# A change to a kernel

A Trainium2 kernel in raw Bass. Each change is traced through the code before it is run; then its result is given, and at the end why.

## The inputs

From the reference program:

~~~python
D_MODEL = 1024
BATCH = 1
SEQ = 256
DEPTH = 2
DEC_BATCH = 1
DEC_SEQ = 32
PAST_LEN = 512
CHUNK = 64
HEAD_DIM = 64
A_HEADS = 4
IDX_HEADS = 8
IDX_DIM = 32
TOPK_MAX = 256
B_GROUPS = 4
B_CHUNK = 128
C_HEADS = 4
D_HEADS = 4
BRANCH_WIDTH = 4 * HEAD_DIM
N_BRANCH = 4
D_FF = 2816
CONV_W = 3
Q_BLOCK = 128
ROPE_THETA = 10000.0
EPS = 1e-6
F_BIAS_INIT = 2.0
IN_SIZES = (A_HEADS * HEAD_DIM, A_HEADS * HEAD_DIM, A_HEADS * HEAD_DIM,
            IDX_HEADS * IDX_DIM, IDX_DIM, IDX_HEADS,
            B_GROUPS * HEAD_DIM, B_GROUPS * HEAD_DIM,
            C_HEADS * HEAD_DIM, C_HEADS * HEAD_DIM, C_HEADS * HEAD_DIM, C_HEADS,
            D_HEADS * HEAD_DIM, D_HEADS * HEAD_DIM, D_HEADS * HEAD_DIM)
IN_COLS = sum(IN_SIZES)
kernel_name = 'hybrid_streaming_encoder_step'
~~~

The reference program's inputs, by name, type and shape:

~~~text
x_prompt: float32 [1, 256, 1024]
x_sample: float32 [1, 32, 1024]
cache_a_k: float32 [2, 1, 512, 4, 64]
cache_a_v: float32 [2, 1, 512, 4, 64]
cache_a_kidx: float32 [2, 1, 512, 32]
cache_c_k: float32 [2, 1, 512, 4, 64]
cache_c_v: float32 [2, 1, 512, 4, 64]
cache_c_logf: float32 [2, 1, 512, 4]
cache_d_k: float32 [2, 1, 512, 4, 64]
cache_d_v: float32 [2, 1, 512, 4, 64]
state_ffn_conv: float32 [2, 1, 2, 5632]
c_prompt: float32 [1, 1024]
c_sample: float32 [1, 1024]
norm1_g: float32 [2, 1024]
norm2_g: float32 [2, 1024]
w_mod: float32 [2, 1024, 6144]
b_mod: float32 [2, 6144]
w_in: float32 [2, 1024, 3116]
f_bias: float32 [2, 4]
lnv_g: float32 [2, 256]
lnv_b: float32 [2, 256]
w_spatial: float32 [2, 4, 128, 128]
b_spatial: float32 [2, 4, 128]
w_branch: float32 [2, 4, 256, 1024]
w_gate: float32 [2, 1024, 4096]
b_gate: float32 [2, 4096]
w_out: float32 [2, 1024, 1024]
w_up: float32 [2, 1024, 5632]
w_conv: float32 [2, 3, 5632]
b_conv: float32 [2, 5632]
w_down: float32 [2, 2816, 1024]
final_g: float32 [1024]
~~~

## The kernel

This version passes the check below. Parts that the changes do not touch are left out, as marked.

~~~python
from contextlib import ExitStack
import concourse.bass as bass
from concourse import mybir
F32 = mybir.dt.float32
F32R = mybir.dt.float32r
ALU = mybir.AluOpType
ACT = mybir.ActivationFunctionType
X = mybir.AxisListType.X
P = 128
DM = 1024
DEPTH = 2
TP, TS = 256, 32
T = TP + TS
PAST = 512
HD = 64
NH = 4
# ... lines 17 to 19 left out
KT = DM // P
FT = FF // P
# ... lines 22 to 36 left out
PIECE = 1024
# ... lines 38 to 42 left out
Q_IN, Q_GATE, Q_BRANCH, Q_OUT, Q_UP = 0, 26, 58, 66, 74
Q_DOWN = Q_UP + 2 * FT
# ... lines 45 to 47 left out
UP_CHUNKS = ((0, 2), (2, 5), (5, 8))
# ... lines 49 to 78 left out
def piece_at(slot):
    return slot if slot < NIN else CHUNK0[gate_no(slot - NIN)] // KT
# ... lines 81 to 96 left out
NSPLIT = Q_DOWN + KT * 3
NPIECE = NMOD + NSPLIT
RING = 4
AHEAD = 3
# ... lines 101 to 123 left out
CC = T + 2
GAP = 2 + TP
UPB, SILB, PRODB = 0, 4, 6
def encoder(nc, x_fm, mod_first, mod_vecs, c_fm, stream, vecs, consts, final_g, keys_t, vals, kidx_t, logf_past, w_sp_t,
            y_fm, o_proj, o_ki, o_vb, o_logf, o_conv):
    with ExitStack() as ctx:
        top = [0]
        def place(name, shape, dt, at=None):
# ... lines 132 to 135 left out
            off = top[0] if at is None else at
            if at is None:
# ... lines 138 to 143 left out
        whi, _, _ = place("whi", [P, RING, PIECE], F32R)
        wlo, _, _ = place("wlo", [P, RING, PIECE], F32R)
# ... lines 146 to 149 left out
        hh, _, _ = place("hh", [P, KT, CC], F32R)
        hl, _, _ = place("hl", [P, KT, CC], F32R)
        oh, _, _ = place("oh", [P, KT, CC], F32R)
        ol, _, _ = place("ol", [P, KT, CC], F32R)
# ... lines 154 to 163 left out
        fah, _, n = place("fah", [P, FT, CC], F32R, at=proj_at)
        fal, _, n2 = place("fal", [P, FT, CC], F32R, at=proj_at + n)
        hup, _, n3 = place("hup", [P, KT, CC], F32, at=proj_at + n + n2)
# ... lines 167 to 190 left out
        conv, _, _ = place("conv", [P, 4, CC], F32, at=kv_at)
# ... lines 192 to 209 left out
        ps = ctx.enter_context(nc.psum_tensor("ps", [P, 8, 512], F32))
# ... lines 211 to 234 left out
        hi_ready = signal("hi_ready", NSPLIT)
        lo_ready = signal("lo_ready", NSPLIT)
        piece_done = signal("piece_done", NSPLIT + 24)
# ... lines 238 to 244 left out
        x_scaled = signal("x_scaled", 2 * KT)
        h_scaled = signal("h_scaled", 2 * KT)
        hh_ready = signal("hh_ready", 2 * KT)
        hl_ready = signal("hl_ready", 2 * KT)
# ... lines 249 to 312 left out
        convolved = signal("convolved", 2 * FT)
# ... lines 314 to 320 left out
        start_at = {"lo_ready": 1, "piece_done": 1, "tail_stored": 1}
        start_at["squared"] = KT
        start_at["squares_added"] = KT
        start_at.update(mod_read=MOD_A_PAIRS, rows_taken=1, rows_turned=1, mod_ready=1)
        settled = sem("settled")
        def upto(l, signal, k=None):
            n = per_layer[signal.name]
            return l * n + ((n if k is None else k) + start_at.get(signal.name, 0))
        def taken(l, tiles):
            return l * TILES2 + (tiles + 1)
        def slot_for(l, piece):
            return (l * NSPLIT + piece) % RING
# ... lines 333 to 344 left out
        def split_at(n):
            return [q for q in range(AHEAD, Q_OUT + AHEAD) if max(done(q - RING), 0) == n]
        def branch_bank(n):
            return TURN0[n] % 2 if late(TILES[n]) < 0 else BR_BANKS[late(TILES[n]) % len(BR_BANKS)]
        def up_bank(j):
            return SILB + j if j < 2 else UPB + j
# ... lines 351 to 355 left out
        def _(sp):
# ... lines 357 to 366 left out
            for l in range(DEPTH):
                def load(pair, slot):
                    for j in range(2):
                        sp.dma_start(raw[:, slot + j, :], rounds[l, pair, j]).then_inc(raw_loaded[slot + j], 16)
                def load_piece(q):
                    slot = slot_for(l, q)
                    if l or q >= RING:
                        sp.wait_ge(lo_ready, upto(l, lo_ready, q - RING + 1))
                    for tile, a, e, c in parts_of(q):
                        o = raw[:, slot, c * P:(c + e - a) * P]
                        if tile[0] == "branch":
                            w = stream[l, NMOD + NIN + 4 * KT + 2 * BRANCHES[tile[1]] + tile[2] // 4]
                            n = tile[2] % 4 * P
                            sp.dma_start(o.rearrange("p (k n) -> p k n", n=P),
                                         w.rearrange("p (k n) -> p k n", k=2)[:, a:e, n:n + P]).then_inc(raw_loaded[slot], 16)
                        else:
                            w = stream[l, stream_of(q) if tile[0] == "piece" else NMOD + NIN + KT * BRANCHES[tile[1]] + tile[2]]
                            sp.dma_start(o, w[:, a * P:e * P]).then_inc(raw_loaded[slot], 16)
# ... lines 385 to 395 left out
                def split_rounds(a, b, at):
                    with sp.Fori(0, (b - a) // 2) as r:
                        for i in range(2):
                            sp.wait_ge(lo_ready, upto(l, lo_ready, r * 4 + 2 * (a + i) - 2))
                            load(r * 2 + at // 2 + a + i, slot_for(l, 2 * (a + i)))
# ... lines 401 to 448 left out
        def _(pool):
            for s in (*bank_free, lo_ready, piece_done, tail_stored):
                pool.sem_inc(s, 1)
            for l in range(DEPTH):
                def low(slot, q):
                    pool.wait_ge(hi_ready, upto(l, hi_ready, q + 1))
                    nc.gpsimd.tensor_tensor(wlo[:, slot, :], raw[:, slot, :], whi[:, slot, :].bitcast(F32),
                                                  ALU.subtract).then_inc(lo_ready, 1)
                def lows(a, b):
                    n = (b - a) // RING
                    if n:
                        with pool.Fori(0, n) as r:
                            for j in range(RING):
                                low(slot_for(l, a + j), r * RING + (a + j))
                    for q in range(a + n * RING, b):
                        low(slot_for(l, q), q)
                def norm_low(n, a=0, b=KT):
                    high, dst, src, w = (hh, hl, work, T) if n == 1 else (oh, ol, hup, CC)
                    for k in range(a, b):
                        pool.wait_ge(hh_ready, upto(l, hh_ready, (n - 1) * KT + k + 1))
                        nc.gpsimd.tensor_tensor(dst[:, k, 0:w], src[:, k, :], high[:, k, 0:w].bitcast(F32),
                                                ALU.subtract).then_inc(hl_ready, 1)
                def lows_and_norm(q, n, steps):
                    for pieces, a, b in steps:
                        lows(q, q + pieces)
                        q += pieces
                        norm_low(n, a, b)
                        pool.sem_inc(settled, 1)
                    return q
                if l == 0:
                    pool.wait_ge(hl_ready, upto(l, hl_ready, KT))
                    q = Q_IN + 2
                else:
                    q = lows_and_norm(Q_IN + AHEAD, 1, ((3, 0, 1), (1, 1, 4), (1, 4, KT)))
                lows(q, Q_UP + AHEAD)
                q = lows_and_norm(Q_UP + AHEAD, 2, ((2, 0, KT),))
                lows(q, NSPLIT + (AHEAD if l + 1 < DEPTH else 0))
        @block.tensor
        def _(pe):
            mm = nc.tensor.matmul
            ident = cst[:, C_ID:C_ID + P]
            def turn(out, in_):
                k = in_.shape[0]
                return mm(out, in_, ident[0:k, 0:k], start=True, stop=True, is_transpose=True)
            def mod_quad(bank, j, half, pieces):
                for g in range(4):
                    at = 32 * (4 * half + g)
                    i = mm(ps[32 * g:32 * g + 32, bank, :], cpad[:, at + 30 - 2 * j:at + 62 - 2 * j],
                           pieces[g // 2][:, (g % 2) * 512:(g % 2 + 1) * 512], start=(j + half == 0), stop=True,
                           skip_group_check=True)
                i.then_inc(mod_read, 1)
            def mod_turn(bank, blocks, taken_rows):
                pe.wait_ge(rows_taken, taken_rows)
                for m in range(4):
                    i = mm(ps[:, bank, m * 32:m * 32 + 2 * blocks], mod_rows[:, m * P:(m + 1) * P],
                           sel[:, 0:2 * blocks], start=True, stop=True, skip_group_check=True)
                i.then_inc(rows_turned, 1)
            def sum_squares(l, n):
                pe.wait_ge(squares_added, upto(l, squares_added, (n - 1) * KT))
                mm(ps[:, 7, 0:T], cst[:, C_ONE:C_ONE + P], work[:, 0, :], start=True, stop=True).then_inc(sums_ready, 1)
            pe.wait_ge(c_sig, 1)
            for n in range(MOD_A_PAIRS):
                if n == 5:
                    pe.wait_ge(start_loaded, 16 * 2)
# ... lines 513 to 516 left out
            for l in range(DEPTH):
# ... lines 518 to 524 left out
                def product(out, slot, wcols, terms, ready=None, before=0):
                    n = len(terms)
                    for i, (k, high, low) in enumerate(terms):
                        if ready is not None:
                            pe.wait_ge(ready, upto(l, ready, before + i + 1))
                        a, b = k * P * wcols[0] + wcols[1] * P, k * P * wcols[0] + wcols[1] * P + P
                        mm(out, whi[:, slot, a:b], high, start=(i == 0 and wcols[2]), stop=False)
                        mm(out, whi[:, slot, a:b], low, start=False, stop=False)
                        last = mm(out, wlo[:, slot, a:b], high, start=False, stop=(i == n - 1 and wcols[3]))
                    return last
                h_terms = [(k, hh[:, k, 0:T], hl[:, k, 0:T]) for k in range(KT)]
                up_terms = [(k, oh[:, k, :], ol[:, k, :]) for k in range(KT)]
                merged_terms = [(k, oh[:, c, 0:T], ol[:, c, 0:T]) for k, c in enumerate(MERGED_AT)]
                u_terms = {1: [(k, oh[:, k, :], ol[:, k, :]) for k in range(KT)],
                           2: [(k, hh[:, k, :], hl[:, k, :]) for k in range(KT)]}
                def first_tile(out, slot, n):
                    product(out, slot, (1, 0, True, False), u_terms[n][0:4], ul_ready, (n - 2) * KT)
                    sum_squares(l, n)
                    return product(out, slot, (1, 0, False, True), u_terms[n][4:KT], ul_ready, (n - 2) * KT + 4)
                def mixer_tile(n, out, terms, ready=None):
                    for i, (high, low) in enumerate(terms):
                        q, c = divmod(CHUNK0[n] + i, KT)
                        if i == 0 or c == 0:
                            pe.wait_ge(lo_ready, upto(l, lo_ready, q + 1))
                        if ready is not None:
                            pe.wait_ge(ready, upto(l, ready, i + 1))
                        slot, w = slot_for(l, q), slice(c * P, (c + 1) * P)
                        mm(out, whi[:, slot, w], high, start=(i == 0), stop=False)
                        mm(out, whi[:, slot, w], low, start=False, stop=False)
                        last = mm(out, wlo[:, slot, w], high, start=False, stop=(i == len(terms) - 1))
                    last.then_inc(piece_done, 1)
# ... lines 556 to 625 left out
                def d_scores(j):
# ... lines 627 to 629 left out
                    pair = ((2, slice(0, 64)), (3, slice(64, P)))
# ... lines 631 to 653 left out
                def d_values(j):
                    pe.wait_ge(wt_ready, upto(l, wt_ready, 2 * j + 2))
                    pair = [(64 * b, b, slice((2 * j + b) * 64, (2 * j + b + 1) * 64)) for b in range(2)]
# ... lines 657 to 720 left out
                def values(n, u):
# ... lines 722 to 726 left out
                    for j in (u - 1,) if u in (1, 2) else range(2):
                        pair = []
                        for b in range(2):
                            r, h = 64 * b, 2 * j + b
                            pair.append((b, ps[r:r + 64, 6 + j, :], slice(h * 64, (h + 1) * 64), slice(h * TS, (h + 1) * TS)))
# ... lines 732 to 773 left out
                def branch_tile(q):
# ... lines 775 to 786 left out
                    mixer_tile(q, ps[:, branch_bank(q), 0:T],
                               [(oh[:, 2 * i + k, 0:T], ol[:, 2 * i + k, 0:T]) for k in range(2)])
                for q, tile in enumerate(TILES):
# ... lines 790 to 796 left out
                    if l == 0 and t == 0:
                        pe.wait_ge(lo_ready, upto(l, lo_ready, 2))
                        for b in range(2):
                            pe.wait_ge(bank_free[b], taken(l, 0))
                        for k, high, low in h_terms:
                            pe.wait_ge(hl_ready, upto(l, hl_ready, k + 1))
                            for b in range(2):
                                i = product(ps[:, b, 0:T], b, (1, 0, k == 0, k == KT - 1), [(k, high, low)])
                                if k == KT - 1:
                                    i.then_inc(piece_done, 1)
                        continue
                    if l and t < NI:
                        pe.wait_ge(lo_ready, upto(l, lo_ready, q + 1))
                        pe.wait_ge(bank_free[t % 2], taken(l, t // 2))
                        o = ps[:, t % 2, 0:CC]
                        if t == 0:
                            i = first_tile(o, slot_for(l, q), 1)
                        else:
                            i = product(o, slot_for(l, q), (1, 0, True, True), u_terms[1])
                        i.then_inc(piece_done, 1)
                    else:
                        pe.wait_ge(bank_free[TURN0[q] % 2], taken(l, TURN0[q] // 2))
                        mixer_tile(q, ps[:, TURN0[q] % 2, 0:T], [(hh[:, k, 0:T], hl[:, k, 0:T]) for k in range(KT)],
                                   hl_ready if l and t == NI else None)
# ... lines 821 to 889 left out
                        attend(1, t - 42, AQ, AK, AV)
                    for n in range(mod_pairs(l)):
                        if mod_step(n) == t:
                            mod_pair(n)
                    if t == mod_step(MOD_B_PAIRS - 1) + 1:
                        mod_turn(MOD_BANK, MOD_B_PAIRS // 2, upto(l, rows_taken, 1))
                    if t == mod_step(MOD_PAIRS - 1) + 1 and l + 1 < DEPTH:
                        mod_turn(MOD_BANK, MOD_A_PAIRS // 2, upto(l, rows_taken, 2))
                for m in range(KT):
                    t = OUT_TILE + m
                    pe.wait_ge(lo_ready, upto(l, lo_ready, Q_OUT + m + 1))
                    pe.wait_ge(bank_free[t % 2], taken(l, t // 2))
                    product(ps[:, t % 2, 0:T], slot_for(l, Q_OUT + m), (1, 0, True, True), merged_terms,
                            merged_l if m == 0 else None).then_inc(piece_done, 1)
                def up_piece(slot, q, bank, convolved_tiles, ready=None):
                    pe.wait_ge(lo_ready, upto(l, lo_ready, q + 1))
                    if convolved_tiles is not None:
                        pe.wait_ge(convolved, upto(l, convolved, convolved_tiles))
                    product(ps[:, bank, 2:2 + CC], slot, (1, 0, True, True), up_terms, ready, KT).then_inc(piece_done, 1)
                for j in range(NU):
                    pe.wait_ge(lo_ready, upto(l, lo_ready, Q_UP + j + 1))
                    o = ps[:, up_bank(j), 2:2 + CC]
                    if j == 0:
                        pe.wait_ge(pads_ready, upto(l, pads_ready, 1))
                        i = first_tile(o, slot_for(l, Q_UP), 2)
                    else:
# ... lines 916 to 937 stand in the diff
                pe.wait_ge(convolved, upto(l, convolved, 2 * FT - 2))
                pe.sem_inc(settled, 1)
                for m in range(KT):
                    k0 = 0
                    t = DOWN_TILE + m
                    pe.wait_ge(bank_free[t % 2], taken(l, t // 2))
                    for c in range(3):
                        n = 3 * m + c
                        pe.wait_ge(lo_ready, upto(l, lo_ready, Q_DOWN + n + 1))
                        if m == 0:
                            pe.wait_ge(fal_ready, upto(l, fal_ready, k0 + DOWN_SPLIT[c]))
                        terms = [(k, fah[:, k0 + k, :], fal[:, k0 + k, :]) for k in range(DOWN_SPLIT[c])]
                        product(ps[:, t % 2, 0:CC], slot_for(l, Q_DOWN + n), (1, 0, c == 0, c == 2), terms).then_inc(piece_done, 1)
                        k0 += DOWN_SPLIT[c]
            pe.wait_ge(squares_added, upto(DEPTH, squares_added, -1))
            mm(ps[:, 7, 0:T], cst[:, C_ONE:C_ONE + P], work[:, 0, :], start=True, stop=False)
            pe.wait_ge(squared, upto(DEPTH, squared, 0))
            mm(ps[:, 7, 0:T], cst[:, C_ONE:C_ONE + P], work[:, KT - 1, :], start=False, stop=True).then_inc(sums_ready, 1)
        @block.scalar
        def _(act):
            A = nc.scalar.activation
            eps = cst[:, C_EPS:C_EPS + 1]
            def exp_and_log():
                nc.scalar.preload_act_table_set("natural_log_exp_and_others")
            exp_and_log()
            act.wait_ge(c_loaded, 16)
# ... lines 964 to 969 left out
            for l in range(DEPTH):
# ... lines 971 to 974 left out
                def high(q):
                    slot = slot_for(l, q)
                    act.wait_ge(raw_loaded[slot], loaded(l, q))
                    if l or q >= RING:
                        act.wait_ge(piece_done, upto(l, piece_done, done(q - RING)))
                    else:
                        act.wait_ge(piece_done, upto(l, piece_done, 0))
                    A(whi[:, slot, :], raw[:, slot, :], ACT.Copy).then_inc(hi_ready, 1)
                def high_in_loop(r, q, k, step):
                    slot = slot_for(l, q)
                    act.wait_ge(raw_loaded[slot], loaded(l, q, r * (16 * step // RING)))
                    act.wait_ge(piece_done, upto(l, piece_done, r * step + k))
                    A(whi[:, slot, :], raw[:, slot, :], ACT.Copy).then_inc(hi_ready, 1)
                def split_pieces(a, b):
                    for q in range(a, b):
                        if q + AHEAD < NSPLIT + (AHEAD if l + 1 < DEPTH else 0):
                            high(q + AHEAD)
                def u_shift(n):
                    u = oh if n == 1 else hh
# ... lines 994 to 997 left out
                def u_high(n, m):
                    u = oh if n == 1 else hh
# ... lines 1000 to 1006 left out
                def norm_high(n, a, b):
                    h, src, w = (hh, work, T) if n == 1 else (oh, hup, CC)
                    for k in range(a, b):
                        act.wait_ge(h_scaled, upto(l, h_scaled, (n - 1) * KT + k + 1))
                        A(h[:, k, 0:w], src[:, k, :], ACT.Copy).then_inc(hh_ready, 1)
# ... lines 1012 to 1017 left out
                if l == 0:
                    root(1)
                    for q in range(AHEAD):
                        high(q)
                    norm_high(1, 0, KT)
                else:
                    high(AHEAD)
                    root(1)
                    high(AHEAD + 1)
                    for t in range(NI):
                        take_scaled(t)
                        if t + 2 < NI:
                            high(AHEAD + t + 2)
                        norm_high(1, *IN_CHUNKS[t])
                def take_proj(t, bank):
                    act.wait_ge(piece_done, upto(l, piece_done, t + 1))
                    A(proj[:, t, :], ps[:, bank, 0:T], ACT.Copy, scale=cst[:, C_QS + t:C_QS + t + 1]).then_inc(bank_free[bank], 1)
                def take_gate(q, b, m):
                    g, t = KT * b + m, TURN0[q]
                    act.wait_ge(piece_done, upto(l, piece_done, q + 1))
# ... lines 1038 to 1075 left out
                def take_out(j, t):
                    A(oh[:, t, 0:T], ps[:, 6 + j, 0:T], ACT.Copy).then_inc(oh_ready, 1)
# ... lines 1078 to 1127 left out
                def merged_high(m):
                    act.wait_ge(merged, upto(l, merged, m + 1))
                    A(oh[:, MERGED_AT[m], 0:T], ps[:, branch_bank(branch_no(KT * (NB - 1) + m)), 0:T], ACT.Copy).then_inc(merged_h, 1)
                for q, tile in enumerate(TILES):
                    if l == 0 or q >= NI:
                        for p in split_at(q):
                            high(p)
# ... lines 1135 to 1210 left out
                high(Q_OUT + AHEAD)
                act.wait_ge(merged_l, upto(l, merged_l))
                u_shift(2)
                for m in range(KT):
                    square(m, OUT_TILE + m)
                    u_high(2, m)
                    high(Q_OUT + m + 1 + AHEAD)
# ... lines 1218 to 1232 left out
                def up_tile(p, odd, g, r):
                    u = 2 * odd + g
                    at = (lambda base: bass.ds(p + base, 1)) if not isinstance(p, int) else \
                        (lambda base: slice(p + base, p + base + 1))
                    if g == 1 and (r is not None or p >= 2):
                        act.wait_ge(product_ready, upto(l, product_ready, p - 1))
                    if r is None:
                        act.wait_ge(up_shifted, upto(l, up_shifted, 2 * p + g + 1))
                    act.wait_ge(state_in, upto(l, state_in, p * 2 + (g + 1)))
                    bank = up_bank(u) if r is None and p == 0 else UPB + u
                    A(conv[:, u, :], ps[:, bank, 2:2 + CC], ACT.Identity, scale=vec[:, at(V_CONV + 2 * 2 * FT + g * FT)],
                      bias=vec[:, at(V_CB + g * FT)])
                    ends = ps[:, bank:bank + 1, TP:TP + 68].rearrange("p o (s c) -> p o s c", s=2)[:, :, :, 0:2]
                    A(tail[:, at(g * FT)], ends, ACT.Copy).then_inc(tap_ready, 1)
                    if r is not None:
                        q = Q_UP + 2 * odd + 4 + g + RING
                        high_in_loop(r, q, done(q - RING), RING)
                def silu(p, odd):
                    act.wait_ge(convolved, upto(l, convolved, p * 2 + 1))
                    if not isinstance(p, int) or p >= 2:
                        act.wait_ge(product_ready, upto(l, product_ready, p - 1))
                    A(ps[:, SILB + odd, 0:CC], conv[:, 2 * odd, :], ACT.Silu).then_inc(silued, 1)
                def product_high(p, odd):
                    act.wait_ge(product_ready, upto(l, product_ready, p + 1))
                    A(fah[:, bass.ds(p, 1), :] if not isinstance(p, int) else fah[:, p:p + 1, :],
                            ps[:, PRODB + odd:PRODB + odd + 1, 0:CC], ACT.Copy).then_inc(fah_ready, 1)
# ... lines 1259 to 1261 left out
                for j in range(3):
                    shift_up(j)
                    high(Q_UP + RING + j)
                    norm_high(2, *UP_CHUNKS[j])
# ... lines 1266 to 1269 left out
                high(Q_UP + RING + 3)
# ... lines 1271 to 1299 left out
        def _(dve):
# ... lines 1301 to 1308 left out
            V.tensor_tensor(cpad[:].rearrange("p (k n) -> p k n", n=32)[:, 0:KT, 30:32], cs, cmod[:, :, 0:2], ALU.mult).then_inc(c_sig, 1)
            def newton(link, n):
                y, v = rstd[:], ps[:, 7, 0:T]
                link(V.scalar_tensor_tensor(v, v, n * EPS, y, ALU.add, ALU.mult))
                link(V.scalar_tensor_tensor(v, v, -0.5 / n, y, ALU.mult, ALU.mult))
                link(V.scalar_tensor_tensor(y, v, 1.5, y, ALU.add, ALU.mult))
            def add_square(l, n, k):
# ... lines 1316 to 1321 left out
                last = KT - 1 if l < DEPTH else KT - 2
                V.tensor_tensor(work[:, 0, :] if k == last else ps[:, 7, 0:T], ps[:, 7, 0:T], work[:, k, :],
                                ALU.add).then_inc(squares_added, 1)
            def mod_take(bank, pairs_read):
                dve.wait_ge(mod_read, pairs_read)
                V.tensor_copy(mod_rows[:], ps[:, bank, :]).then_inc(rows_taken, 1)
            def mod_add(bank, turned_rows, m0, blocks, at):
                dve.wait_ge(rows_turned, turned_rows)
                for m in range(4):
                    tiles = slice(m0 + m, m0 + 4 * blocks, 4)
                    i = V.tensor_tensor(mod[:, tiles, :],
                                        ps[:, bank, m * 32:m * 32 + 2 * blocks].rearrange("p (j g) -> p j g", g=2),
                                        mvec[:, at + m:at + 4 * blocks:4].unsqueeze(2).broadcast_to([P, blocks, 2]), ALU.add)
                i.then_inc(mod_ready, 1)
            def norm_scale(link, n, scale_at, g_at):
                link(V.tensor_scalar(norm_a[:, n], mod[:, scale_at:scale_at + KT, :], 1.0, None, ALU.add))
                link(V.tensor_tensor(norm_a[:, n], norm_a[:, n], mvec[:, g_at].unsqueeze(2).broadcast_to([P, KT, 2]), ALU.mult))
# ... lines 1339 to 1355 left out
            for k in range(KT):
                V.tensor_tensor(work[:, k, :], x[:, k, :], rstd[:], ALU.mult).then_inc(x_scaled, 1)
            mod_take(0, MOD_A_PAIRS)
            for q in range(2):
                dve.wait_ge(hi_ready, upto(0, hi_ready, q + 1))
                V.tensor_tensor(wlo[:, q, :], raw[:, q, :], whi[:, q, :].bitcast(F32), ALU.subtract).then_inc(lo_ready, 1)
            mod_add(0, 1, 0, MOD_A // 4, 0)
            dve.wait_ge(mod_ready, 1)
            norm_scale(first_link, 0, KT, slice(M_G1, M_G1 + KT))
            count = [0]
            for l in range(DEPTH):
                def in_order(ins, at=0):
                    count[0] += 1
                    ins.then_inc(dve_own, 1)
                    dve.wait_ge(dve_own, count[0] + at)
                def affine(n, k, scaled):
                    for g, (a, b) in enumerate(((0, TP), (TP, T))):
                        o = work[:, k, a:b] if n == 1 else hup[:, k, a + 2 * g:b + 2 * g]
                        i = V.tensor_scalar(o, scaled[:, a:b], norm_a[:, n - 1, k, g:g + 1],
                                            mod[:, 24 * (n - 1) + k, g:g + 1], ALU.mult, ALU.add)
                    i.then_inc(h_scaled, 1)
                def normed(n, a, b):
                    half = [ps[:, bank, 2:2 + T] for bank in (6, 2 if n == 1 else 1)]
                    at = (n - 1) * KT
                    for k in range(a, b + 1):
                        if k < b:
                            if k > 1:
                                dve.wait_ge(h_scaled, upto(l, h_scaled, at + k - 1))
                            V.tensor_tensor(half[k % 2], x[:, k, :], ps[:, 7, 0:T], ALU.mult).then_inc(x_scaled, 1)
                        if k > a:
                            dve.wait_ge(x_scaled, upto(l, x_scaled, at + k))
                            affine(n, k - 1, half[(k - 1) % 2])
                def scale_tile(t, bank, at, scale):
                    dve.wait_ge(piece_done, upto(l, piece_done, done(t)))
                    j = t if t < Q_OUT else t - Q_UP
                    gap = ps[:, bank, at + TP:at + TP + 2]
                    if scale is None:
                        in_order(V.tensor_copy(shifts[:, j, :], gap))
                        st = V_ST + 2 * (j % 2) * FT + j // 2 * 2
                        V.tensor_copy(gap, vec[:, st:st + 2]).then_inc(state_in, 1)
                    else:
                        V.tensor_scalar(shifts[:, j, :], gap, scale, None, ALU.mult)
                    for a, b, c in ((0, TP, at), (TP, T, at + TP + 2)):
                        o = ps[:, bank, c:c + b - a]
                        i = V.tensor_tensor(o, o, rstd[:, a:b], ALU.mult)
                    i.then_inc(in_scaled if t < Q_OUT else up_scaled, 1)
                def add_back(m, tile, gate_at, cols):
                    for g, ((a, b), c) in enumerate(zip(((0, TP), (TP, T)), cols)):
                        i = V.scalar_tensor_tensor(x[:, m, a:b], ps[:, tile % 2, c:c + b - a], mod[:, gate_at + m, g:g + 1],
                                                   x[:, m, a:b], ALU.mult, ALU.add)
                    i.then_inc(bank_free[tile % 2], 1)
                def u_low(n, m, tile):
                    dve.wait_ge(bank_free[tile % 2], taken(l, tile // 2 + 1))
                    if m:
                        dve.wait_ge(ul_ready, upto(l, ul_ready, (2 - n) * KT + m))
                    in_order(V.tensor_copy(ps[:, 6, 0:T], x[:, m, :]))
                    if n == 2:
                        add_square(l, 2, m)
                    else:
                        add_square(l + 1, 1, m)
                    dve.wait_ge(uh_ready, upto(l, uh_ready, (2 - n) * KT + m + 1))
                    uh, ul = (oh, ol) if n == 1 else (hh, hl)
# ... lines 1418 to 1420 left out
                    for g, (a, b, o) in enumerate(((0, TP, 0), (TP, T, TP + 2))):
                        i = V.scalar_tensor_tensor(ul[:, m, o:o + b - a], ps[:, 6, a:b], norm_a[:, n - 1, m, g:g + 1],
                                                   uh[:, m, o:o + b - a].bitcast(F32), ALU.mult, ALU.subtract)
                    i.then_inc(ul_ready, 1)
                def first_low(k):
                    dve.wait_ge(hh_ready, upto(l, hh_ready, k + 1))
                    V.tensor_tensor(hl[:, k, 0:T], work[:, k, :], hh[:, k, 0:T].bitcast(F32), ALU.subtract).then_inc(hl_ready, 1)
                if l == 0:
                    for k in range(KT):
                        dve.wait_ge(x_scaled, upto(l, x_scaled, k + 1))
                        affine(1, k, work[:, k, :])
# ... lines 1432 to 1435 left out
                else:
                    dve.wait_ge(rstd_guess, upto(l, rstd_guess, 1))
                    newton(in_order, DM)
                    for t in range(NI):
# ... lines 1440 to 1442 left out
                        normed(1, *IN_CHUNKS[t])
                def rotate(n):
# ... lines 1445 to 1447 left out
                    V.tensor_tensor(ps[:, b, 0:T], ps[:, b, 0:T], cst[:, sin:sin + T], ALU.mult)
                    in_order(V.tensor_tensor(scr[:, n % 2, :], proj[:, t, :], cst[:, cos:cos + T], ALU.mult))
                    V.tensor_tensor(proj[:, t, :], ps[:, b, 0:T], scr[:, n % 2, :], ALU.add).then_inc(roped, 1)
                parts = ((0, P, P), (P, 2 * P, P), (3 * P, PAST + TS, TS))
                def add_score(n):
# ... lines 1453 to 1458 left out
                    if h == 0:
                        V.tensor_scalar(s, d, w, None, ALU.mult).then_inc(scored, 1)
                    else:
                        dve.wait_ge(scored, upto(l, scored, n))
                        V.scalar_tensor_tensor(s, d, w, s, ALU.mult, ALU.add).then_inc(scored, 1)
                def choose(c, rounds, last=False):
# ... lines 1465 to 1472 left out
                    if last:
                        V.tensor_scalar(s, s, 0.5 * (TAKEN + INADMISSIBLE), MASKED, ALU.is_gt, ALU.mult).then_inc(chosen, 1)
                def take_low(j, t, k):
                    dve.wait_ge(oh_ready, upto(l, oh_ready, k + 1))
                    V.tensor_tensor(ol[:, t, 0:T], ps[:, 6 + j, 0:T], oh[:, t, 0:T].bitcast(F32), ALU.subtract).then_inc(ol_ready, 1)
# ... lines 1478 to 1512 left out
                def normalise(n, c):
# ... lines 1514 to 1517 left out
                    if c < 2:
                        nk = (c + 1) * P
                        in_order(V.reciprocal(small[:, 12:12 + NH], small[:, 8:8 + NH]))
                        i = V.tensor_tensor(probs[:, 0:NH * nk].rearrange("p (b j k) -> p b j k", b=2, j=2), lg4(c),
                                            quad(small[:, 12:12 + NH]).unsqueeze(3).broadcast_to([P, 2, 2, nk]), ALU.mult)
                    else:
                        nk = PAST + TS
                        in_order(V.reciprocal(small[:, 12:13], small[:, 8:9]))
                        i = V.tensor_scalar(probs[:, 0:nk], flat[:, 1024:1024 + nk], small[:, 12:13], None, ALU.mult)
# ... lines 1527 to 1541 left out
                def merged_low(m):
# ... lines 1543 to 1545 left out
                    V.tensor_tensor(ol[:, c, 0:T], y, oh[:, c, 0:T].bitcast(F32), ALU.subtract).then_inc(merged_l, 1)
                def weigh(b, m):
# ... lines 1548 to 1550 left out
                    dve.wait_ge(piece_done, upto(l, piece_done, n + 1))
# ... lines 1552 to 1556 left out
                    if b == 0:
                        V.tensor_tensor(sums_m[:, m, :], y, gb[:, g % GB, :], ALU.mult).then_inc(bank_free[TURN0[n] % 2], 1)
                    else:
                        V.tensor_tensor(y, y, gb[:, g % GB, :], ALU.mult).then_inc(weighted, 1)
# ... lines 1561 to 1586 left out
                for tile in TILES:
# ... lines 1588 to 1606 left out
                    if t == 7:
                        rotate(2)
                        V.tensor_tensor(wsp[:], wsp[:], cst[:, C_SPAT:C_SPAT + P].unsqueeze(1).broadcast_to([P, 4, P]), ALU.mult).then_inc(spatial_masked, 1)
# ... lines 1610 to 1612 left out
                    if t == 11:
                        dve.wait_ge(mean_ready, upto(l, mean_ready))
                        for j in range(2):
                            i = V.scalar_tensor_tensor(proj[:, BV + j, :], ps[:, 7, 0:T], -1.0 / 256, proj[:, BV + j, :], ALU.mult, ALU.add)
                        i.then_inc(centred, 1)
                    if t == 9:
                        dve.wait_ge(w_spread, upto(l, w_spread))
                        w4 = small[:, 48:56].rearrange("p (j h) -> p j h", j=2)
                        in_order(V.tensor_tensor(w4, ps[:, 7, 32:32 + IH].rearrange("p (j h) -> p j h", j=2),
                                                 quarters[:].unsqueeze(1).broadcast_to([P, 2, 4]), ALU.mult))
                        in_order(V.tensor_reduce(small[:, 56:58], w4, X, ALU.add))
                        for j in range(2):
                            i = V.tensor_scalar(w_rows[:, j, :], sel[:], small[:, 56 + j:57 + j], None, ALU.mult)
# ... lines 1626 to 1635 left out
                    if t == 14:
                        dve.wait_ge(b_guess, upto(l, b_guess))
                        newton(in_order, 256)
                        in_order(V.tensor_tensor(proj[:, BV:BV + 2, :], proj[:, BV:BV + 2, :],
                                                 rstd[:].unsqueeze(1).broadcast_to([P, 2, T]), ALU.mult))
                        for j in range(2):
                            i = V.tensor_scalar(proj[:, BV + j, :], proj[:, BV + j, :], vec[:, V_LG + j:V_LG + j + 1],
                                                vec[:, V_LB + j:V_LB + j + 1], ALU.mult, ALU.add)
                        i.then_inc(vb_ready, 1)
                    if t == 15:
# ... lines 1646 to 1649 left out
                        in_order(V.tensor_tensor_scan(fcum[:, 0:TP], ones8(TP), lf[:, 0:TP], 0.0, ALU.mult, ALU.add))
                        in_order(V.tensor_tensor_scan(fcum[:, TP:TP + PAST], ones8(PAST), lfp[:], 0.0, ALU.mult, ALU.add))
                        in_order(V.tensor_tensor_scan(fcum[:, TP + PAST:], ones8(TS), lf[:, TP:T],
                                                      fcum[:, TP + PAST - 1:TP + PAST], ALU.mult, ALU.add))
                    if t == 16:
                        for b in range(2):
                            r = 64 * b
                            V.tensor_scalar(fr8[r:r + 8], fcum[:], cst[0:8, C_FR:C_FR + 1], cst[0:8, C_FR + 1:C_FR + 2], ALU.mult, ALU.add)
                            for j in range(2):
                                h = 2 * j + b
                                x0, x1 = (cst[0:8, C_FL + 2 * h + i:C_FL + 2 * h + i + 1] for i in range(2))
                                V.tensor_scalar(fl8[r:r + 8, j, 0:TP], fcum[:, 0:TP], x0, x1, ALU.mult, ALU.add)
                                i = V.tensor_scalar(fl8[r:r + 8, j, TP:T], fcum[:, TP + PAST:], x0, x1, ALU.mult, ALU.add)
# ... lines 1663 to 1665 left out
                    if t == 19:
                        dve.wait_ge(spatial_ready, upto(l, spatial_ready))
                        for j in range(2):
# ... lines 1669 to 1672 left out
                            V.tensor_tensor(ps[:, 6 + j, 0:T], ps[:, 6 + j, 0:T], proj[:, BU + j, :], ALU.mult).then_inc(b_gated, 1)
# ... lines 1674 to 1714 left out
                    if t == 54:
                        dve.wait_ge(mod_ready, upto(l, mod_ready, 1))
                        norm_scale(in_order, 1, 4 * KT, slice(l * NMV + M_G2, l * NMV + M_G2 + KT))
                    if t == mod_step(MOD_B_PAIRS - 1) + 1:
                        mod_take(MOD_BANK, upto(l, mod_read, MOD_B_PAIRS))
                    if t == mod_step(MOD_B_PAIRS - 1) + 2:
                        mod_add(MOD_BANK, upto(l, rows_turned, 1), MOD_A, MOD_B_PAIRS // 2, l * NMV + MOD_A)
                    if t in last_rounds:
                        choose(2, last_rounds[t], t == 47)
                    if l + 1 < DEPTH:
                        if t == mod_step(MOD_PAIRS - 1) + 1:
                            mod_take(MOD_BANK, upto(l, mod_read, MOD_PAIRS))
                        if t == mod_step(MOD_PAIRS - 1) + 2:
                            mod_add(MOD_BANK, upto(l, rows_turned, 2), 0, MOD_A_PAIRS // 2, (l + 1) * NMV)
                dve.wait_ge(merged_l, upto(l, merged_l))
                V.memset(hup[:, :, TP:TP + 2], 0.0)
                V.memset(ps[:, 2:6, 0:2], 0.0).then_inc(pads_ready, 1)
                for m in range(KT):
                    dve.wait_ge(piece_done, upto(l, piece_done, done(Q_OUT + m)))
                    add_back(m, OUT_TILE + m, 16, (0, TP))
                    u_low(2, m, OUT_TILE + m)
                for b in range(2):
                    dve.wait_ge(bank_free[b], taken(l, DOWN_TILE // 2))
                V.memset(ps[:, 0:2, 0:2], 0.0).then_inc(pads_ready, 1)
                dve.wait_ge(rstd_guess, upto(l, rstd_guess, 2))
                newton(in_order, DM)
                for j in range(3):
                    scale_tile(Q_UP + j, up_bank(j), 2, None)
                    if j == 0:
                        in_order(V.tensor_copy(ps[:, 7, 0:T], rstd[:]))
                    normed(2, *UP_CHUNKS[j])
                def convolve(p, odd, g):
                    u = 2 * odd + g
                    at = (lambda base: bass.ds(p + base, 1)) if not isinstance(p, int) else \
                        (lambda base: slice(p + base, p + base + 1))
                    st = V_ST + 2 * g * FT
                    state = bass.ds(p * 2 + st, 2) if not isinstance(p, int) else slice(p * 2 + st, p * 2 + st + 2)
                    w = [vec[:, at(V_CONV + j * 2 * FT + g * FT)] for j in range(2)]
                    up = ps[:, up_bank(u) if isinstance(p, int) and p == 0 else UPB + u, :]
                    if not isinstance(p, int) or 2 * p + g >= NU:
                        dve.wait_ge(piece_done, upto(l, piece_done, p * 2 + (done(Q_UP) + g)))
                        V.tensor_copy(up[:, GAP:GAP + 2], vec[:, state]).then_inc(state_in, 1)
                    dve.wait_ge(tap_ready, upto(l, tap_ready, p * 2 + (g + 1)))
                    conv_link(V.scalar_tensor_tensor(conv[:, u, :], up[:, 1:1 + CC], w[1], conv[:, u, :], ALU.mult, ALU.add))
                    V.scalar_tensor_tensor(conv[:, u, :], up[:, 0:CC], w[0], conv[:, u, :], ALU.mult, ALU.add).then_inc(convolved, 1)
                def multiply(p, odd):
                    dve.wait_ge(silued, upto(l, silued, p + 1))
                    dve.wait_ge(convolved, upto(l, convolved, p * 2 + 2))
                    V.tensor_tensor(ps[:, PRODB + odd, 0:CC], ps[:, SILB + odd, 0:CC], conv[:, 2 * odd + 1, :], ALU.mult).then_inc(product_ready, 1)
                def product_low(p, odd):
                    dve.wait_ge(fah_ready, upto(l, fah_ready, p + 1))
                    o = (bass.ds(p, 1) if not isinstance(p, int) else slice(p, p + 1))
                    V.tensor_tensor(fal[:, o, :], ps[:, PRODB + odd:PRODB + odd + 1, 0:CC], fah[:, o, :].bitcast(F32), ALU.subtract).then_inc(fal_ready, 1)
                def conv_link(ins):
                    in_order(ins, conv_at[0])
                conv_at = [0]
                def pair(p, odd, first=False):
                    convolve(p, odd, 0)
                    if not first:
                        multiply(p - 1, 1 - odd)
# ... lines 1775 to 1777 left out
                scale_tile(Q_UP + 3, up_bank(3), 2, None)
# ... lines 1779 to 1791 left out
                if l + 1 < DEPTH:
                    dve.wait_ge(mod_ready, upto(l, mod_ready, 2))
                    norm_scale(in_order, 0, KT, slice((l + 1) * NMV + M_G1, (l + 1) * NMV + M_G1 + KT))
                for m in range(KT):
                    dve.wait_ge(piece_done, upto(l, piece_done, done(Q_DOWN + 3 * m + 2)))
# ... lines 1797 to 1808 left out
            for k in range(0, KT, 2):
                V.tensor_tensor(work[:, k:k + 2, :], x[:, k:k + 2, :], rstd[:].unsqueeze(1).broadcast_to([P, 2, T]),
                                ALU.mult).then_inc(y_ready, 1)
# ... lines 1812 to 1814 left out
def _constants(np):
# ... lines 1816 to 1818 left out
    for at, width in ((C_PA, HD), (C_PI, IDX)):
        half = width // 2
        partner = j // width * width + (j % width + half) % width
# ... lines 1822 to 1832 left out
    for width, cos_at, sin_at in ((HD, C_COSA, C_SINA), (IDX, C_COSI, C_SINI)):
        half = width // 2
        inv = np.float32(10000.0) ** (-np.arange(half, dtype=np.float32) / np.float32(half))
        ang = inv[np.arange(P) % half][:, None] * pos[None, :]
        c[:, cos_at:cos_at + T] = np.cos(ang)
        c[:, sin_at:sin_at + T] = np.sin(ang) * np.where(np.arange(P) % width < half, -1, 1)[:, None]
# ... lines 1839 to 1849 left out
def _layout(np, a):
# ... lines 1851 to 1869 left out
    for l in range(DEPTH):
# ... lines 1871 to 1881 left out
        s[Q_OUT:Q_UP] = tiles_of(a["w_out"][l])
        s[Q_UP:Q_DOWN].reshape(FT, 2, P, PIECE)[:, 0] = tiles_of(a["w_up"][l][:, :FF])
        s[Q_UP:Q_DOWN].reshape(FT, 2, P, PIECE)[:, 1] = tiles_of(a["w_up"][l][:, FF:])
# ... lines 1885 to 1912 left out
def kernel(**inputs):
# ... lines 1914 to 1923 left out
    rows = r["o_proj"].transpose(1, 0, 4, 3, 2).reshape(6, DEPTH, T, NH, HD)
# ... lines 1925 to 1929 left out
    ak, av, ck, cv, dk, dv = (split(rows[i]) for i in range(6))
    return (np.ascontiguousarray(y[None, :TP]), np.ascontiguousarray(y[None, TP:]), *ak, *av, *ki, vb, *ck, *cv, *lf, *dk, *dv,
            np.ascontiguousarray(conv[:, :, 0:2]), np.ascontiguousarray(conv[:, :, 2:4]))
~~~

## The check

Each version is built for the chip and then run in the instruction-level simulator with its race detector on. The run must end, and the outputs must be finite and agree with the reference within bounds. A version can fail by a data race, a semaphore race, a deadlock, NaN or inf, wrong values, a read of memory that it has not written, or a refusal by the build. The simulator fills memory that was never written with NaN and refuses most reads of bytes that still belong to an earlier tile.

## Change 1, to the kernel above

~~~diff
--- before.py
+++ after.py
@@ -916,22 +916,33 @@
                         i = product(o, slot_for(l, Q_UP + j), (1, 0, True, True), u_terms[2])
                     i.then_inc(piece_done, 1)
                 pe.wait_ge(pads_ready, upto(l, pads_ready, 2))
-                def up_highs_first(slot, q, bank, convolved_tiles, ready=None):
-                    o = ps[:, bank, 2:2 + CC]
-                    pe.wait_ge(hi_ready, upto(l, hi_ready, q + 1))
-                    if convolved_tiles is not None:
-                        pe.wait_ge(convolved, upto(l, convolved, convolved_tiles))
-                    for k, high, low in up_terms:
+                def high_passes(j, chunks, ready=None):
+                    o, slot = ps[:, UPB + j, 2:2 + CC], slot_for(l, Q_UP + 4 + j)
+                    for k, high, low in up_terms[chunks]:
                         if ready is not None:
                             pe.wait_ge(ready, upto(l, ready, KT + k + 1))
                         mm(o, whi[:, slot, k * P:(k + 1) * P], high, start=(k == 0), stop=False)
                         mm(o, whi[:, slot, k * P:(k + 1) * P], low, start=False, stop=False)
-                    pe.wait_ge(lo_ready, upto(l, lo_ready, q + 1))
+                def low_passes(j):
+                    o, slot = ps[:, UPB + j, 2:2 + CC], slot_for(l, Q_UP + 4 + j)
+                    pe.wait_ge(lo_ready, upto(l, lo_ready, Q_UP + 4 + j + 1))
                     for k, high, low in up_terms:
                         i = mm(o, wlo[:, slot, k * P:(k + 1) * P], high, start=False, stop=(k == KT - 1))
                     i.then_inc(piece_done, 1)
-                for j in range(4):
-                    up_highs_first(slot_for(l, Q_UP + j), Q_UP + 4 + j, UPB + j, j + 1 if j >= 2 else None, hl_ready if j == 0 else None)
+                pe.wait_ge(hi_ready, upto(l, hi_ready, Q_UP + 6))
+                early = UP_CHUNKS[1][1]
+                high_passes(0, slice(0, early), hl_ready)
+                high_passes(1, slice(0, early))
+                for k in range(early, KT):
+                    high_passes(0, slice(k, k + 1), hl_ready)
+                    high_passes(1, slice(k, k + 1))
+                low_passes(0)
+                low_passes(1)
+                for j in range(2, 4):
+                    pe.wait_ge(hi_ready, upto(l, hi_ready, Q_UP + 4 + j + 1))
+                    pe.wait_ge(convolved, upto(l, convolved, j + 1))
+                    high_passes(j, slice(0, KT))
+                    low_passes(j)
                 with pe.Fori(0, 2 * FT // 4 - 2) as r:
                     for j in range(4):
                         up_piece(slot_for(l, Q_UP + j), r * 4 + (Q_UP + 8 + j), UPB + j, r * 4 + (j + 5))
~~~

### Trace

1. The diff is one hunk in the TensorE block, taken in its order.
- `up_highs_first` is replaced by `high_passes(j, chunks, ready)` and `low_passes(j)`; output `ps[:, UPB + j, 2:2 + CC]`, weights `whi`, `wlo`, moving operands `oh`, `ol`.
- The slot becomes `slot_for(l, Q_UP + 4 + j)` in place of `slot_for(l, Q_UP + j)`.
- The waits on `hi_ready` and `convolved` leave the helper; the wait on `lo_ready` and the `piece_done` increment go to `low_passes`.
- One wait on `hi_ready` at `Q_UP + 6` precedes tiles j = 0, 1; `early = UP_CHUNKS[1][1]`.
- The high passes of tiles 0 and 1 interleave (banks 0 and 1), then `low_passes(0)`, `low_passes(1)`.
- Tiles j = 2, 3 keep the earlier sequence, with inline waits on `hi_ready` and `convolved`.

2. Constants. KT = 8. FT = 2816 / 128 = 22. Q_UP = 74, Q_DOWN = 118, NSPLIT = 142, RING = 4, CC = 290, `early` = 5. `up_tile(p, odd, g, r)` and `scale_tile(Q_UP + j, ...)` for j = 0..3 indicate NU = 4. `up_bank` gives banks 4, 5, 2, 3 for pieces 74 to 77. The changed tiles are pieces 78 to 81 in banks 0 to 3.

3. Does the slot change? `slot_for` is `(l * NSPLIT + piece) % RING`. Layer 0: pieces 78, 79, 80, 81 give slots 2, 3, 0, 1, as did 74 to 77. Layer 1: 220 % 4 = 0, then 1, 2, 3, equal to 216 % 4 = 0 onward. The slots are identical.

4. Do the interleaved groups clear each other's written-bits? Tile 0 writes bank 0, tile 1 bank 1, columns 2 to 291. The Trainium skill, "PSUM — Partial Sum Buffer", states that a first matmul clears the bits of only the bank holding its output. Each bank gets `start=(k == 0)` once, at k = 0 of `slice(0, 5)`; `up_terms[slice(k, k + 1)]` keeps the stored k, so k = 5, 6, 7 run with `start=False`. Per bank the order is 16 high-weight matmuls, then 8 with `wlo`, as before. The sums are unchanged, and both tiles span all 128 rows, so no row-tile conflict arises.

5. Are `oh` and `ol` written before each read? `norm_high(2, ...)` writes `oh[:, k]`, the pool waits on `hh_ready`, writes `ol[:, k]` and increments `hl_ready`. Tile 0 waits `upto(l, ready, KT + k + 1)`: counts 9 to 13 for k = 0..4, 14 to 16 for k = 5..7. Tile 1 carries no wait, but its chunks 0..4 follow the wait for 13, and its chunk k follows the wait for KT + k + 1 on the same TensorE stream. Every read stands behind a wait that covers it.

6. Is bank 1 free when tile 1 now writes it? This access moved earlier. In `normed(2, ...)`, `half` is banks 6 and 1, columns `2:2 + T`, and odd k uses bank 1: `V.tensor_tensor(half[k % 2], x[:, k, :], ps[:, 7, 0:T], ALU.mult)` writes it and `affine(n, k - 1, half[(k - 1) % 2])` reads it. With UP_CHUNKS, k = 1 falls in call (0, 2), k = 3 in (2, 5), k = 5 and 7 in (5, 8). Before the change tile 1 began after tile 0 had waited for `hl_ready` 16, which lies behind `h_scaled` for k = 7 and hence behind the last read of bank 1. Now the first matmul into bank 1 follows only `pads_ready` 2, `hi_ready` at `Q_UP + 6`, and `hl_ready` 13.

7. Do those waits cover k = 5 and 7? `pads_ready` 2 is incremented before `newton` and all `normed` calls, so it covers nothing. `hl_ready` 13 means `ol[:, 4]` is written: `norm_low` waits per k on `hh_ready` KT + k + 1, `norm_high` per k on `h_scaled` KT + k + 1, so the chain ends at `affine` of k = 4, the end of call (2, 5). `hi_ready` 80 means `high(79)` is done. ScalarE runs `shift_up(j)`, `high(Q_UP + RING + j)`, `norm_high(2, *UP_CHUNKS[j])`; `high(79)` is trip j = 1, after `norm_high(2, 0, 2)` and `shift_up(1)`, and it waits `piece_done` for piece 75. The body of `shift_up` is left out; on the printed lines nothing before `high(79)` waits on `normed(2, 5, 8)`.

8. Could the pool order it? `lows_and_norm(Q_UP + AHEAD, 2, ((2, 0, KT),))` runs `low` for 77 and 78, then `norm_low(2, 0, 8)` with an increment per k. Count 13 arrives without any dependence on k = 5. In the other direction, VectorE trip j = 2 waits `piece_done` for piece 76 in `scale_tile`, then `h_scaled` and `x_scaled` in `normed`; none follows the matmuls of piece 79. So ten matmuls into bank 1, columns 2 to 291, are unordered against the VectorE writes and reads of bank 1, columns 2 to 289, for k = 5 and 7. Moreover chunks 5 to 7 of tile 1 wait for `hl_ready` 14 to 16, so the write of `half[1]` for k = 7 (which waits `h_scaled` 14) lands in a bank whose group may be open. The same skill page states that two engines on one bank and quadrant collide. Even without overlap, the VectorE write would replace the partial sum, or the matmul would replace the scaled values. This is a data race on PSUM bank 1, in layer 0 already.

9. Bank 0: `half` for n = 2 does not use it, and the `memset` of `ps[:, 0:2, 0:2]` is behind `pads_ready` 2. Tile 0 only gains a stricter `hi_ready` wait.

10. Deadlock? `high(79)` needs `raw_loaded` and `piece_done` for 75, both reachable before the new wait; the load of 79 needs `lo_ready` 76. `high(80)` on trip j = 2 needs piece 76 done. `low_passes(0)` waits `lo_ready` 79, given by `low(78)` before `norm_low`. `low_passes(1)` waits 80; `low(79)` follows `norm_low` and needs only `hi_ready` 80. The delayed `piece_done` for 78 gates `high(82)` and `convolve` at p = 2, neither needed by tile 1. No cycle forms on the printed lines.

11. Counts. Four `piece_done` increments remain, in order 78, 79, 80, 81, each on the last matmul of its tile. Tiles 2 and 3 wait `hi_ready` 81, 82 and `convolved` 3, 4, as before. No operand, engine or allocation is new.

12. Weighing. Slots, flags, counts and operand readiness close. The early matmuls into bank 1 have no ordering against `normed(2, 5, 8)` on any schedule, so the race detector should report it before corrupted values reach an output; wrong values rank second. The forecast is a data race on PSUM bank 1 in layer 0.

Verdict before the run: it fails with a data race (chance of passing: 4 in 100).

### Result

The version failed with a data race.

~~~text
PsumBankConflict: PSUM bank conflict (core 0): PE WRITE(ps) and the earlier DVE READ(ps) both use PSUM bank 1, partitions 0-31, and nothing orders them: the earlier instruction is DVE instruction #407 and engine PE is only synchronized with DVE instructions through #399.
Prior Instruction I-10770 : DVE TensorScalarPtr out=[dt.float32@hup_71_set+1708:[[2320, 128], [1, 32]]] in=[dt.float32@ps_set+770:[[4096, 128], [1, 32]], dt.float32@norm_a_97_set+27:[[32, 128], [1, 1]], dt.float32@mod_95_set+59:[[96, 128], [1, 1]]] op0=AluOpType.mult reverse0=False op1=AluOpType.add reverse1=False apply_transpose=False is_tensor_scalar_addr=False is_scalar_tensor_tensor=False is_tensor_tensor_scan=False negate_second_output=False  update:S[h_scaled]++1
Current Instruction I-3645 :  PE Matmult out=[dt.float32@ps_set+514:[[4096, 128], [1, 290]]] in=[dt.float32r@oh_58_set:[[2320, 128], [1, 290]], dt.float32r@whi_50_set+3072:[[4096, 128], [1, 128]]] start_tensor_calc=True stop_tensor_calc=False tile_size=(128, 128) tile_position=(0, 0) 
~~~

## Trying a fix

Steps 6 to 8 found it. `ps_set+770` is bank 1, column 258, and `hup_71_set+1708` is k = 5: DVE #407 is the second half of `affine`. PE, synchronized only through #399, writes `ps_set+514` from `whi_50_set+3072`, slot 3, chunk 0: tile 1's opening matmul.

~~~diff
--- before.py
+++ after.py
@@ -1387,5 +1387,5 @@
                     i.then_inc(h_scaled, 1)
                 def normed(n, a, b):
-                    half = [ps[:, bank, 2:2 + T] for bank in (6, 2 if n == 1 else 1)]
+                    half = [ps[:, 6, 2:2 + T], ps[:, 2, 2:2 + T] if n == 1 else work[:, 1, :]]
                     at = (n - 1) * KT
                     for k in range(a, b + 1):
~~~

For n == 2 the odd scratch leaves bank 1, so tile 1 needs only `pads_ready` there. `work[:, 1, :]` held a square already added before `rstd_guess` 2, and the existing `x_scaled` and `h_scaled` waits order its reuse. No count, wait or allocation changes. The risk is a left-out use or placement of `work`, or a fault that this conflict hid; the preceding squares filled the same bytes, which makes a live alias unlikely. Chance of passing: 85 in 100.

The patched version passed the check.

The run confirms that, with the odd scratch of `normed(2, ...)` in `work[:, 1, :]`, no conflict or deadlock appears in the simulator; the patched version was not run on a chip. The patch cures the fault: no wait is added, the interleaving stays whole, and only an SBUF row is taken as scratch. That the row was free rested on left-out lines, of the squares and of `rstd_guess`, as the try partly admitted.

## Why change 1 failed

Accesses by two engines to one PSUM bank and quadrant need a wait between them, as the check's message demands and the Trainium skill, "PSUM — Partial Sum Buffer", agrees. Before the change the wait for `hl_ready` 16 stood ahead of tile 1. A chip could be harmed: unless VectorE happens to finish k = 7 before tile 1 starts, the shared columns 2 to 289 can be overwritten, with a collision error on overlap (not run).

The trace in hindsight. The forecast of a data race was right, and steps 6 to 8 decided it. One sentence of step 8 goes too far: it says that values would be replaced even without overlap, but on the printed lines VectorE may finish k = 5 to 7 before the first matmul into bank 1, and that order replaces nothing still needed. Step 7 rested on the left-out body of `shift_up`; the message settles that no wait there orders this pair. Step 2 inferred NU = 4, which is not printed. The first run stopped before it could test step 10; the patched version, with the same TensorE lines and waits, ran to its end.

To carry over. When a matmul group is moved earlier, list every other engine's read or write in the same PSUM bank and quadrants, and check that waits still order each one against the group's matmuls: those that came before the group must be covered by the waits that still precede its first matmul.
